# A change to a kernel

A Trainium2 kernel in raw Bass. Each change is traced through the code before it is run; then its result is given, and at the end why.

## The inputs

From the reference program:

~~~python
D_MODEL = 1024
BATCH = 1
SEQ = 512
DEPTH = 1
DEC_BATCH = 1
DEC_SEQ = 64
PAST_LEN = 512
CHUNK = 64
HEAD_DIM = 64
SWA_HEADS = 8
SWA_KV_HEADS = 2
SWA_GROUP = SWA_HEADS // SWA_KV_HEADS
WINDOW = 128
WINDOW_CHUNKS = WINDOW // CHUNK
SB_HEADS = 8
SB_BLOCK = 128
N_BUCKETS = 32
MAX_DISTANCE = 128
D_FF = 4 * D_MODEL
EPS = 1e-6
NEG_INF = -1e30
SWA_Q = SWA_HEADS * HEAD_DIM
SWA_KV = SWA_KV_HEADS * HEAD_DIM
SB_W = SB_HEADS * HEAD_DIM
D_IN = SWA_Q + 2 * SWA_KV + 3 * SB_W + 2 * D_MODEL
SPLITS = (SWA_Q, SWA_Q + SWA_KV, SWA_Q + 2 * SWA_KV, SWA_Q + 2 * SWA_KV + SB_W,
          SWA_Q + 2 * SWA_KV + 2 * SB_W, SWA_Q + 2 * SWA_KV + 3 * SB_W)
kernel_name = "streaming_swa_sink_stickbreak_hybrid_step"
_drawn_inputs = setup_inputs
def setup_inputs(seed: int = 0) -> dict:
    key = jax.random.key(seed)
    ks = jax.random.split(key, 20)
    f = jnp.float32
    def nrm(k, shape, scale):
        return jax.random.normal(k, shape, f) * scale
    swa_cache = min(WINDOW, PAST_LEN)
    return {
        "x_prompt": nrm(ks[0], (BATCH, SEQ, D_MODEL), 1.0),
        "x_sample": nrm(ks[1], (DEC_BATCH, DEC_SEQ, D_MODEL), 1.0),
        "cache_swa_k": nrm(ks[2], (DEPTH, DEC_BATCH, swa_cache, SWA_KV_HEADS, HEAD_DIM), 1.0),
        "cache_swa_v": nrm(ks[3], (DEPTH, DEC_BATCH, swa_cache, SWA_KV_HEADS, HEAD_DIM), 1.0),
        "cache_sb_k": nrm(ks[4], (DEPTH, DEC_BATCH, PAST_LEN, SB_HEADS, HEAD_DIM), 1.0),
        "cache_sb_v": nrm(ks[5], (DEPTH, DEC_BATCH, PAST_LEN, SB_HEADS, HEAD_DIM), 1.0),
        "rel_bias_table": nrm(ks[6], (N_BUCKETS, SWA_HEADS), 0.1),
        "g_norm1": 1.0 + nrm(ks[7], (DEPTH, D_MODEL), 0.05),
        "w_in": nrm(ks[8], (DEPTH, D_MODEL, D_IN), D_MODEL ** -0.5),
        "swa_sinks": nrm(ks[9], (DEPTH, SWA_HEADS), 0.5),
        "w_proj_a": nrm(ks[10], (DEPTH, SWA_Q, D_MODEL), SWA_Q ** -0.5),
        "w_proj_b": nrm(ks[11], (DEPTH, SB_W, D_MODEL), SB_W ** -0.5),
        "w_out": nrm(ks[12], (DEPTH, D_MODEL, D_MODEL), D_MODEL ** -0.5),
        "g_norm2": 1.0 + nrm(ks[13], (DEPTH, D_MODEL), 0.05),
        "w_up": nrm(ks[14], (DEPTH, D_MODEL, D_FF), D_MODEL ** -0.5),
        "w_down": nrm(ks[15], (DEPTH, D_FF, D_MODEL), D_FF ** -0.5),
        "g_final": 1.0 + nrm(ks[16], (D_MODEL,), 0.05),
    }
def setup_inputs(seed=0):
    import zlib
    import numpy as np
    out = dict(_drawn_inputs(seed))
    spreads = {}
    factors = {'cache_sb_k': 2.857, 'rel_bias_table': 8.0, 'swa_sinks': 8.0}
    for name, (base, spread) in spreads.items():
        noise = np.random.default_rng([zlib.crc32(name.encode()), seed]).standard_normal(out[name].shape)
        drawn = base * np.exp(spread * noise) if base else spread * noise
        out[name] = __import__('jax').numpy.asarray(drawn.astype(out[name].dtype))
    for name, factor in factors.items():
        out[name] = (out[name] * factor).astype(out[name].dtype)
    return out
~~~

## The kernel

This version passes the check below. Parts that the changes do not touch are left out, as marked.

~~~python
from contextlib import ExitStack
import numpy as np
import concourse.bass as bass
from concourse import mybir
F32 = mybir.dt.float32
F32R = mybir.dt.float32r
BF16 = mybir.dt.bfloat16
I32 = mybir.dt.int32
ALU = mybir.AluOpType
ACT = mybir.ActivationFunctionType
P = 128
D = 1024
KT = D // P
SEQ, NEW = 512, 64
TOK = SEQ + NEW
# ... lines 16 to 18 left out
HD, SBH, SWH, KVH = 64, 8, 8, 2
# ... lines 20 to 27 left out
NB, RELS = 32, 384
SBW = 1408
KEYS = SEQ + WIN + NEW
def width(t):
    return P if t < TT else NEW
def build(nc, x_prompt, x_sample, cache_swa_k, cache_swa_v, cache_sb_k, cache_sb_v, rel_table, g1, w_in, sinks,
          w_pa, w_pb, w_out, g2, w_up, w_down, gf, consts, onehot, y_prompt, y_sample, p_swa_k, p_swa_v,
          p_sb_k, p_sb_v, s_swa_k, s_swa_v, s_sb_k, s_sb_v):
    with ExitStack() as ctx:
        def sem(name):
            return ctx.enter_context(nc.semaphore(name))
# ... lines 39 to 47 left out
        w_hi = keep("w_hi", [P, 4, KT, P], F32R)
        w_lo = keep("w_lo", [P, 4, KT, P], F32R)
        raw = keep("raw", [P, 2, KT, 2 * P])
# ... lines 51 to 67 left out
        rtok = keep("rtok", [P, 8])
# ... lines 69 to 111 left out
        x_rows = work("x_rows", [P, TT + 1, D], 61952)
        junk = work("junk", [P, D], 82432)
# ... lines 114 to 126 left out
        gf_b = work("gf_b", [P, D], 91136)
        rrep2 = work("rrep2", [P, TT + 1, P], 95232)
        sq_sum = work("sq_sum", [P, TOK], 97792)
        x_out = work("x_out", [P, TT + 1, D], 0)
# ... lines 131 to 145 left out
        ss_ready, ss_out, mean_ready, root_ready, rtok_ready = sem("ss_ready"), sem("ss_out"), sem("mean_ready"), sem("root_ready"), sem("rtok_ready")
# ... lines 147 to 164 left out
        gate_ready, ma_gated = sem("gate_ready"), sem("ma_gated")
        mf_ready, m_hi_ready, m_ready = sem("mf_ready"), sem("m_hi_ready"), sem("m_ready")
        x_back = sem("x_back")
        sq_ready, sq_added, h2_hi_ready, h2_ready = sem("sq_ready"), sem("sq_added"), sem("h2_hi_ready"), sem("h2_ready")
# ... lines 169 to 177 stand in the diff
            return slice(0, WIN + NEW) if t == TT else slice(P, 2 * P) if t == 0 else slice(0, 2 * P)
        def sw_first(t):
            return 2 * P - WIN - NEW if t == TT else 0
        def sample_pT(kb, kn):
# ... lines 182 to 208 left out
            return 6 + (before + steps) // KT if (before + steps) // KT > before // KT else None
        def up_panel(c, n):
            return c * 8 + (50 + n)
        def up_raw(c, n):
# ... lines 213 to 218 stand in the diff
        block = ctx.enter_context(nc.Block())
        @block.sync
        def _(sp_):
            def load(slot, d, view, free):
                if free is not None:
                    sp_.wait_ge(w_lo_ready, free)
                for h in range(2):
                    sp_.dma_start(raw[:, slot, 4 * h:4 * h + 4, :], view(h)).then_inc(raw_in[slot], 16)
# ... lines 227 to 232 left out
            for part in range(2):
                cols = slice(part * D // 2, (part + 1) * D // 2)
                sp_.dma_start(x_rows[:, 0:TT, cols], x_prompt.rearrange("(t p) d -> p t d", p=P)[:, :, cols]).then_inc(x_in[part], 16)
# ... lines 236 to 259 left out
            with sp_.Fori(0, 3) as i:
# ... lines 261 to 265 left out
            for rows, prompt, sample in ((kaR[:, 0, :], p_swa_k, None), (vaR[:, 0, :], p_swa_v, None)):
                sp_.dma_start(prompt, rows).then_inc(stored, 16)
            sp_.dma_start(s_swa_k[0:NEW, :], ckaR[NEW:P, :]).then_inc(stored, 16)
            sp_.dma_start(s_swa_k[NEW:P, :], kaR[0:NEW, 1, :]).then_inc(stored, 16)
            sp_.dma_start(s_swa_v[0:NEW, :], vaR[NEW:P, 1, :]).then_inc(stored, 16)
            sp_.dma_start(s_swa_v[NEW:P, :], vaR[0:NEW, 2, :]).then_inc(stored, 16)
            sp_.wait_ge(stored, 6 * 16)
# ... lines 273 to 279 left out
            for rows, prompt, sample in ((kR, p_sb_k, s_sb_k), (vR, p_sb_v, s_sb_v)):
                sp_.dma_start(prompt.rearrange("(t p) n -> p t n", p=P), rows[:, 0:TT, :]).then_inc(stored, 16)
                sp_.dma_start(sample, rows[0:NEW, TT, :]).then_inc(stored, 16)
            with sp_.Fori(0, 3) as i:
# ... lines 284 to 294 left out
            sp_.dma_start(gf_b[:], gf.unsqueeze(0).to_broadcast([P, D])).then_inc(gf_in, 16)
            def load_up(c, i):
                for h in range(2):
                    sp_.dma_start(raw[:, 1 - i % 2, 4 * h:4 * h + 4, :], w_up.rearrange("(k p) n -> p k n", p=P)
                                  [:, 4 * h:4 * h + 4, bass.ts(c * 4 + i, 256)]).then_inc(raw_in[1 - i % 2], 16)
            def load_down(c, p):
                for h in range(2):
                    sp_.dma_start(raw[:, 1 - p % 2, 4 * h:4 * h + 4, :], w_down.rearrange("(c j two p) n -> c two p j n", two=2, j=4, p=P)
                                  [c, h, :, :, p * 256:(p + 1) * 256]).then_inc(raw_in[1 - p % 2], 16)
            def downs(c):
                for p in range(4):
# ... lines 306 to 312 stand in the diff
                sp_.wait_ge(w_lo_ready, 48 + 2 * i)
                load_up(0, i)
            for c in range(3):
# ... lines 316 to 332 stand in the diff
        def _(pool):
            def split(slot, rs, j, ready):
                pool.wait_ge(w_hi_ready, ready)
                for k in range(0, KT, 4):
                    last = nc.gpsimd.tensor_tensor(w_lo[:, slot, k:k + 4, :], raw[:, rs, k:k + 4, j * P:(j + 1) * P],
                                                   w_hi[:, slot, k:k + 4, :].bitcast(F32), ALU.subtract)
# ... lines 339 to 344 left out
            def stage_low(i, q, done, count):
                pool.wait_ge(done, count)
                pool.wait_ge(kq_hi_ready, i * 2 + (q + 1))
                own, other = slice(q * HD, (q + 1) * HD), slice((1 - q) * HD, (2 - q) * HD)
                nc.gpsimd.tensor_tensor(q_lo[q][own], qkvT[own, i + QB, 0:SEQ], q_hi[q][own].bitcast(F32), ALU.subtract)
                nc.gpsimd.tensor_tensor(k_st[q][other], qkvT[own, i + KB, 0:SEQ], k_st[q][own].bitcast(F32), ALU.subtract)
                nc.gpsimd.tensor_tensor(q_lo[q][other], qkvT[own, i + QB, 0:SEQ], q_hi[q][own].bitcast(F32), ALU.subtract).then_inc(kq_ready, 1)
                pool.wait_ge(kq_ready, i * 2 + (q + 1))
            with pool.Fori(0, 5) as b:
# ... lines 354 to 365 left out
            unit_splits(6)
            with pool.Fori(7, 9) as b:
                unit_splits(b)
            unit_splits(9, stage=False)
# ... lines 370 to 388 stand in the diff
                act.wait_ge(raw_in[1 - j // 2], loads * 32)
                act.wait_ge(tile_out, 2 * panel - 6)
                nc.scalar.activation(w_hi[:, slot4(j), :, :], raw[:, 1 - j // 2, :, (j % 2) * P:(j % 2 + 1) * P],
                                     ACT.Copy).then_inc(w_hi_ready, 1)
            def round_at(n):
                act.wait_ge(raw_in[n // 2 % 2], (n // 4 + 1) * 32)
                act.wait_ge(tile_out, 2 * n - 6)
                nc.scalar.activation(w_hi[:, n % 4, :, :], raw[:, n // 2 % 2, :, (n % 2) * P:(n % 2 + 1) * P], ACT.Copy).then_inc(w_hi_ready, 1)
# ... lines 397 to 402 left out
            def squares(n, t):
                w = width(t)
# ... lines 405 to 412 left out
            for k in range(KT):
                act.wait_ge(xT_ready, k + 1)
                nc.scalar.activation(a_hi[:, k, :], xT[:, k, :], ACT.Copy, scale=gcol[:, k:k + 1]).then_inc(h_hi_ready, 1)
# ... lines 416 to 418 left out
                if k in (3, 5):
                    act.wait_ge(raw_in[0], 32)
                    j = (k - 3) // 2
                    nc.scalar.activation(w_hi[:, j, :, :], raw[:, 0, :, j * P:(j + 1) * P], ACT.Copy).then_inc(w_hi_ready, 1)
            squares(4, 3)
            act.wait_ge(mean_ready, 1)
            nc.scalar.activation(rtok[:, 0:TT + 1], ss[:, 0:TT + 1], ACT.Sqrt).then_inc(root_ready, 1)
            act.preload_act_table_set("natural_log_exp_and_others")
            act.wait_ge(frow_out, 1)
            nc.scalar.activation(frow[:], pan[0:SWH, 1, 0, 0:RELS], ACT.Copy).then_inc(frow_ready, 1)
            act.wait_ge(raw_in[1], 32)
            for j in range(2):
                nc.scalar.activation(w_hi[:, 2 + j, :, :], raw[:, 1, :, j * P:(j + 1) * P], ACT.Copy).then_inc(w_hi_ready, 1)
            def qa_high(f):
                act.wait_ge(tile_taken, 2 * (2 + f) + 2)
                for e in range(2):
                    own = slice(e * HD, (e + 1) * HD)
                    last = nc.scalar.activation(qa_st[own, e, f, :], qkvT[own, QA + f, :], ACT.Copy)
# ... lines 437 to 439 left out
            for e in range(KVH):
                own = slice(e * HD, (e + 1) * HD)
                for half in (slice(0, HD), slice(HD, P)):
                    nc.scalar.activation(ka_hi[half, e, 0:SEQ], qkvT[own, KA, 0:SEQ], ACT.Copy)
                    last = nc.scalar.activation(ka_hi[half, e, SEQ + WIN:], qkvT[own, KA, SEQ:TOK], ACT.Copy)
# ... lines 445 to 450 left out
            def exps(g):
                t, r = SW_ORDER[g % 5], g % 2
                w, ks = width(t), sw_cols(t)
# ... lines 454 to 458 left out
            def normalise(g):
                t, r = SW_ORDER[g % 5], g % 2
                w, ks = width(t), sw_cols(t)
                act.wait_ge(rden_ready, g + 1)
                for e in range(2):
                    last = nc.scalar.activation(s_sw[0:w, r, e, ks], s_sw[0:w, r, e, ks], ACT.Copy, scale=rden[0:w, r, e:e + 1])
                last.then_inc(p_ready, 1)
            def take_pT(g):
                t, r = SW_ORDER[g % 5], g % 2
                act.wait_ge(pT_out, g + 1)
                if t == TT:
                    for kb, kn in ((0, P), (1, NEW)):
                        last = nc.scalar.activation(pT_hi[0:kn, r, 2 * kb:2 * kb + 2, 0:NEW], sample_pT(kb, kn), ACT.Copy)
# ... lines 472 to 494 left out
            for j in range(4):
                act.wait_ge(ckT_out, j + 1)
                nc.scalar.activation(cKT[:, j, :], att[:, 2 + j % 2, :], ACT.Copy).then_inc(ckT_ready, 1)
            round_at(21)
            def take_v_rows(n):
                t = V_ORDER[n]
                act.wait_ge(vrows_out, n + 1)
                nc.scalar.activation(vR[0:width(t), t, :], V_BANKS[n][0:width(t), :], ACT.Copy).then_inc(vrows_ready, 1)
# ... lines 503 to 530 left out
            def stage_high(i, q):
# ... lines 532 to 534 left out
                nc.scalar.activation(q_hi[q][other], qkvT[own, i + QB, 0:SEQ], ACT.Copy).then_inc(kq_hi_ready, 1)
            for u in range(2):
# ... lines 537 to 547 left out
                act.wait_ge(stored, (6 + 4) * 16)
                nc.scalar.activation(ob_hi[u * HD:(u + 1) * HD, :, SEQ:TOK], att[0:HD, 3, 0:4 * NEW].rearrange("p (h n) -> p h n", h=4),
                                     ACT.Copy).then_inc(sbo_hi, 1)
# ... lines 551 to 556 left out
            def sb_pair(i, with_gates=True, stage=True):
                for q in range(2):
# ... lines 559 to 573 left out
                    nc.scalar.activation(ob_hi[own, i, 0:SEQ], att[0:HD, 3, :], ACT.Copy).then_inc(sbo_hi, 1)
                    nc.scalar.activation(ob_lo[own, i, 0:SEQ], att[HD:P, 3, :], ACT.Copy).then_inc(ob_low, 1)
            sb_pair(0, with_gates=False)
            with act.Fori(1, 3) as i:
# ... lines 578 to 580 left out
            for n in range(KT):
                act.wait_ge(mf_ready, n + 1)
                nc.scalar.activation(a_hi[:, proj_tile(n), :], mg[:, n % 2, 1, :], ACT.Copy).then_inc(m_hi_ready, 1)
                if n % 2:
                    round_next(9, n // 2)
            for n in range(KT):
                act.wait_ge(tile_taken, 2 * (first_panel(10) + n) + 2)
                nc.scalar.activation(h_hi[:, n, :], xT[:, n, :], ACT.Copy, scale=gcol[:, KT + n:KT + n + 1]).then_inc(h2_hi_ready, 1)
# ... lines 589 to 591 left out
            def root(n, cols=slice(0, TT + 1)):
                act.wait_ge(mean_ready, n)
                nc.scalar.activation(rtok[:, cols], ss[:, cols], ACT.Sqrt).then_inc(root_ready, 1)
            def round_up(c, n):
                act.wait_ge(raw_in[1 - n // 2 % 2], up_raw(c, n))
                nc.scalar.activation(w_hi[:, slot4(n % 4), :, :], raw[:, 1 - n // 2 % 2, :, (n % 2) * P:(n % 2 + 1) * P], ACT.Copy).then_inc(w_hi_ready, 1)
            def pair_high(c, p, step):
                rs = 1 - p % 2
                if step == 0:
                    act.wait_ge(raw_in[rs], down_raw(c, p))
                    nc.scalar.activation(w_hi[:, 2, :, :], raw[:, rs, :, 0:P], ACT.Copy).then_inc(d_hi, 1)
                elif step == 1:
                    act.wait_ge(sum_ready, c * 16 + (4 * p + 2))
                    nc.scalar.activation(w_hi[:, 3, :, :], S_f[:, 0:2, :, :].rearrange("p s j n -> p (s j) n"), ACT.Copy).then_inc(d_hi, 1)
                elif step == 2:
                    nc.scalar.activation(w_hi[:, 0, 0:4, :], raw[:, rs, 4:8, P:2 * P], ACT.Copy).then_inc(d_hi, 1)
                    act.wait_ge(sum_ready, c * 16 + (4 * p + 3))
                    nc.scalar.activation(w_hi[:, 0, 4:8, :], S_f[:, S_OF["S4"], :, :], ACT.Copy).then_inc(d_hi, 1)
                else:
                    act.wait_ge(sum_ready, c * 16 + (4 * p + 4))
                    nc.scalar.activation(w_hi[:, 1, 0:4, :], S_f[:, S_OF["S3"], :, :], ACT.Copy).then_inc(d_hi, 1)
            def up_tile(c, n, norm=False):
# ... lines 614 to 622 left out
                if n % 2 == 0:
                    nc.scalar.activation(F_hi[:, 0, j, :], up_f[:, 0, 0:HALF], ACT.Copy).then_inc(u_hi_ready, 1)
                else:
                    nc.scalar.activation(F_hi[:, 1:3, j, :], halves(up_f[:, 1, :]), ACT.Copy).then_inc(u_hi_ready, 1)
                    act.wait_ge(t_ready, c * 4 + (j + 1))
                    nc.scalar.activation(F_hi[:, 3:7, j, :], T_f[:], ACT.Copy).then_inc(t_hi_ready, 1)
# ... lines 629 to 638 left out
            with act.Fori(0, 3) as c:
# ... lines 640 to 644 left out
            def square(b, tile, cols, taken_by, added):
                act.wait_ge(taken, TAKEN0 + taken_by)
                if added:
                    act.wait_ge(sq_added, added)
                nc.scalar.activation(sq2[:, b, cols], xT[:, tile, cols], ACT.Square).then_inc(sq_ready, 1)
            for p in range(3):
                if p:
                    for b in range(2):
                        square(b, 2 * p - 2 + b, slice(0, TOK), 7 * (12 + p) - 1 + b, 11 + 2 * p - 4 + b + 1 if p > 1 else None)
                down_pair(3, p)
            for b in range(2):
                square(b, 4 + b, slice(0, TOK), 7 * 15 - 1 + b, 14 + b)
            square(0, 6, EARLY, 7 * 15 + 4, 16)
# ... lines 658 to 673 stand in the diff
            act.wait_ge(y_ready_a, 2)
            act.dma_start(y_prompt[3 * P:4 * P, :], x_out[:, 3, :]).then_inc(stored, 16)
        @block.vector
        def _(dve):
# ... lines 678 to 681 left out
            def constants():
# ... lines 683 to 685 left out
                nc.vector.tensor_scalar(prefix[:], cst[:, 0:P], -1.0, -1.0, ALU.mult, ALU.add)
# ... lines 687 to 691 left out
                nc.vector.tensor_scalar(nsink[:], nsink[:], -1.0, None, ALU.mult).then_inc(consts_ready, 1)
            def h_low(k):
                dve.wait_ge(h_hi_ready, k + 1)
                dve.wait_ge(xT_ready, k + 1)
                nc.vector.scalar_tensor_tensor(out=a_lo[:, k, :], in0=xT[:, k, :], scalar=gcol[:, k:k + 1],
                                               in1=a_hi[:, k, :].bitcast(F32), op0=ALU.mult, op1=ALU.subtract).then_inc(h_ready, 1)
# ... lines 698 to 707 left out
            def token_rms(n, spread=True, cols=slice(0, TT + 1)):
                dve.wait_ge(root_ready, n)
                nc.vector.reciprocal(rtok[:, cols], rtok[:, cols]).then_inc(newton, 1)
                dve.wait_ge(newton, 3 * n - 2)
                nc.vector.scalar_tensor_tensor(out=corr[:, cols], in0=rtok[:, cols], scalar=-0.5, in1=rtok[:, cols],
                                               op0=ALU.mult, op1=ALU.mult).then_inc(newton, 1)
                dve.wait_ge(newton, 3 * n - 1)
                nc.vector.tensor_tensor(corr[:, cols], corr[:, cols], ss[:, cols], ALU.mult).then_inc(newton, 1)
                dve.wait_ge(newton, 3 * n)
                nc.vector.scalar_tensor_tensor(out=rtok[:, cols], in0=corr[:, cols], scalar=1.5, in1=rtok[:, cols],
                                               op0=ALU.add, op1=ALU.mult).then_inc(rtok_ready, 1)
                dve.wait_ge(rtok_ready, n)
                if spread:
                    out = (rrep, rrep2)[n - 1]
                    nc.vector.tensor_copy(out[:], rtok[:, 0:TT + 1].unsqueeze(2).to_broadcast([P, TT + 1, P])).then_inc(rrep_ready, 1)
# ... lines 723 to 726 left out
            nc.vector.tensor_scalar(ss[:, 0:TT + 1], ss[:, 0:TT + 1], 1.0 / D, EPS, ALU.mult, ALU.add).then_inc(mean_ready, 1)
            token_rms(1)
            def take_qkv(panel, tile, buf):
                dve.wait_ge(tile_out, 2 * panel + 2)
                nc.vector.scalar_tensor_tensor(out=halves(qkvT[:, tile, :]), in0=pan_out(buf), scalar=qscale_of(tile),
                                               in1=halves(rms[:]), op0=ALU.mult, op1=ALU.mult).then_inc(tile_taken, 2)
            def qscale_of(tile):
                return qscale[:, bass.ds(tile, 1)] if not isinstance(tile, int) else qscale[:, tile:tile + 1]
            def qa_low(f):
                dve.wait_ge(qa_hi_ready, f + 1)
                for e in range(2):
                    own, other = slice(e * HD, (e + 1) * HD), slice((1 - e) * HD, (2 - e) * HD)
                    last = nc.vector.tensor_tensor(qa_st[other, e, f, :], qkvT[own, QA + f, :], qa_st[own, e, f, :].bitcast(F32), ALU.subtract)
# ... lines 740 to 745 left out
            for n in range(KVH):
                own = slice(n * HD, (n + 1) * HD)
                for half in (slice(0, HD), slice(HD, P)):
                    nc.vector.tensor_tensor(ka_lo[half, n, 0:SEQ], qkvT[own, KA, 0:SEQ], ka_hi[own, n, 0:SEQ].bitcast(F32), ALU.subtract)
                    nc.vector.tensor_tensor(ka_lo[half, n, SEQ + WIN:], qkvT[own, KA, SEQ:TOK], ka_hi[own, n, SEQ + WIN:].bitcast(F32), ALU.subtract)
# ... lines 751 to 754 left out
            for n in range(KVH):
                for half in (slice(0, HD), slice(HD, P)):
                    last = nc.vector.tensor_copy(ka_hi[half, n, SEQ:SEQ + WIN], cache_k[n * HD:(n + 1) * HD])
# ... lines 758 to 786 left out
            def scores(g):
# ... lines 788 to 798 left out
                nc.vector.scalar_tensor_tensor(out=negm[0:w, r, :], in0=mx[0:w, r, :], scalar=-1.0, in1=ns,
                                               op0=ALU.mult, op1=ALU.min).then_inc(negm_ready, 1)
                dve.wait_ge(negm_ready, g + 1)
                nc.vector.tensor_tensor(snk[0:w, r, :], negm[0:w, r, :], ns, ALU.subtract).then_inc(snk_ready, 1)
# ... lines 803 to 820 left out
            def outputs(g):
# ... lines 822 to 828 left out
                for e in range(2):
                    cols = oa_hi[e * HD:(e + 1) * HD, pair, c0:c0 + w]
# ... lines 831 to 853 left out
            dve.wait_ge(stored, 6 * 16)
# ... lines 855 to 871 left out
            def sb_sums(u, order, wid, adds, between=None):
                added = 0
                for n, bank in enumerate(order):
# ... lines 875 to 890 left out
                    nc.vector.tensor_tensor(sp_lo[:, cs], sp[:, cs], sp_hi[:, cs].bitcast(F32), ALU.subtract).then_inc(sp_split, 1)
            for u in range(2):
# ... lines 893 to 900 left out
                dve.wait_ge(stored, (6 + 4) * 16)
                nc.vector.tensor_tensor(ob_lo[u * HD:(u + 1) * HD, :, SEQ:TOK], att[0:HD, 3, 0:4 * NEW].rearrange("p (h n) -> p h n", h=4),
                                        ob_hi[u * HD:(u + 1) * HD, :, SEQ:TOK].bitcast(F32), ALU.subtract).then_inc(sbo_taken, 1)
            def take_gate(i, j):
# ... lines 905 to 908 left out
                nc.vector.tensor_tensor(halves(gate[:, t, :]), pan_out(j % 2), halves(rms[:]), ALU.mult).then_inc(tile_taken, 2)
            def gate_m(t):
                dve.wait_ge(gate_ready, t + 1)
                nc.vector.tensor_tensor(m_a[:, t, :], m_a[:, t, :], gate[:, t, :], ALU.mult).then_inc(ma_gated, 1)
            def take_ob(i, q):
# ... lines 914 to 917 left out
                nc.vector.tensor_tensor(obt[own, :], att[0:HD, 3, :], ob_hi[own, i, 0:SEQ].bitcast(F32), ALU.subtract).then_inc(obt_ready, 1)
# ... lines 919 to 921 left out
            for i in range(4):
                for q in range(2):
# ... lines 924 to 932 left out
                    else:
# ... lines 934 to 936 left out
                        nc.vector.tensor_tensor(v_st[:, :, :, 1, :], v, v_st[:, :, :, 0, :].bitcast(F32), ALU.subtract).then_inc(v_ready, 1)
# ... lines 938 to 940 left out
                    for n, bank in enumerate(PROMPT_ORDER):
                        cs = slice(BANK[bank], BANK[bank] + PROMPT_W[bank])
                        dve.wait_ge(a_hi_ready, w * 3 + (n + 1))
                        nc.vector.tensor_tensor(sp_lo[:, cs], sp[:, cs], sp_hi[:, cs].bitcast(F32), ALU.subtract).then_inc(a_split, 1)
# ... lines 945 to 950 left out
            def m_low(n):
                dve.wait_ge(m_hi_ready, n + 1)
                nc.vector.tensor_tensor(a_lo[:, proj_tile(n), :], mg[:, n % 2, 1, :], a_hi[:, proj_tile(n), :].bitcast(F32),
                                        ALU.subtract).then_inc(m_ready, 1)
            dve.wait_ge(ma_gated, KT)
            dve.wait_ge(gate_ready, 2 * KT)
            for n in range(KT):
                dve.wait_ge(tile_out, 2 * first_panel(9) + n + 1)
                nc.vector.tensor_tensor(halves(mg[:, n % 2, 0, :]), pan_out(n % 2), halves(gate[:, proj_tile(n), :]), ALU.mult).then_inc(tile_taken, 1)
# ... lines 960 to 964 left out
            nc.vector.memset(sq_sum[:], 0.0).then_inc(sq_added, 2)
            dve.wait_ge(x_back, 16)
            for n in range(KT):
# ... lines 968 to 970 left out
                nc.vector.scalar_tensor_tensor(out=h_lo[:, n, :], in0=xT[:, n, :], scalar=gcol[:, KT + n:KT + n + 1],
                                               in1=h_hi[:, n, :].bitcast(F32), op0=ALU.mult, op1=ALU.subtract).then_inc(h2_ready, 1)
                dve.wait_ge(sq_ready, n + 1)
                dve.wait_ge(sq_added, n + 2)
                nc.vector.tensor_tensor(sq_sum[:], sq_sum[:], sq[:, n % 2, :], ALU.add).then_inc(sq_added, 1)
            def mean(n):
                dve.wait_ge(ss_out, n)
                nc.vector.tensor_scalar(ss[:, 0:TT], att[:, 0, 0:TT], 1.0 / D, EPS, ALU.mult, ALU.add)
                nc.vector.tensor_scalar(ss[0:NEW, TT:TT + 1], att[0:NEW, 0, TT:TT + 1], 1.0 / D, EPS, ALU.mult, ALU.add).then_inc(mean_ready, 1)
            mean(1)
            token_rms(2)
            def up_tile(c, n, middle=None):
                j, b, number = n // 2, n % 2, up_panel(c, n)
                dve.wait_ge(tile_out, 2 * number + 2)
                nc.vector.tensor_tensor(halves(up_t[:, b, :]), pan_out(b), halves(rms[:]), ALU.mult).then_inc(tile_taken, 2)
                dve.wait_ge(tile_taken, 2 * number + 2)
                nc.vector.scalar_tensor_tensor(out=up_f[:, b, :], in0=up_t[:, b, :], scalar=0.0, in1=up_t[:, b, :],
                                               op0=ALU.max, op1=ALU.mult).then_inc(uf_ready, 1)
                dve.wait_ge(uf_ready, c * 8 + (n + 1))
                if b == 0:
                    nc.vector.tensor_tensor(T_f[:, 0, :], up_f[:, 0, high], up_f[:, 0, low], ALU.subtract).then_inc(t_part, 1)
                    dve.wait_ge(u_hi_ready, c * 8 + (n + 1))
                    nc.vector.tensor_tensor(F_lo[:, 0, j, :], up_f[:, 0, low], F_hi[:, 0, j, :].bitcast(F32), ALU.subtract).then_inc(forms_ready, 1)
                else:
                    dve.wait_ge(t_part, c * 8 + (2 * j + 1))
                    nc.vector.tensor_tensor(T_f[:, 1, :], up_f[:, 1, high], T_f[:, 0, :], ALU.subtract).then_inc(t_part, 1)
                    nc.vector.tensor_tensor(T_f[:, 2, :], up_f[:, 1, high], up_f[:, 0, high], ALU.subtract)
                    dve.wait_ge(t_part, c * 8 + (2 * j + 2))
                    nc.vector.tensor_tensor(T_f[:, 3, :], T_f[:, 1, :], up_f[:, 1, low], ALU.subtract).then_inc(t_ready, 1)
                    dve.wait_ge(u_hi_ready, c * 8 + (n + 1))
                    nc.vector.tensor_tensor(F_lo[:, 1:3, j, :], halves(up_f[:, 1, :]), F_hi[:, 1:3, j, :].bitcast(F32), ALU.subtract).then_inc(forms_ready, 1)
# ... lines 1002 to 1004 left out
                    nc.vector.tensor_tensor(F_lo[:, 3:7, j, :], T_f[:], F_hi[:, 3:7, j, :].bitcast(F32), ALU.subtract).then_inc(forms_ready, 1)
            def quarter(p, row, col):
                return raw[:, 1 - p % 2, 4 * col:4 * col + 4, row * P:(row + 1) * P]
            def sums_read(c, p, count):
                if p or not isinstance(c, int) or c:
# ... lines 1010 to 1014 left out
            def sum_2(c, p):
                dve.wait_ge(sum_ready, c * 16 + (4 * p + 1))
                nc.vector.tensor_tensor(S_f[:, S_OF["S2"], :, :], S_f[:, S_OF["S1"], :, :], quarter(p, 0, 0), ALU.subtract).then_inc(sum_ready, 1)
            def sum_4(c, p):
                dve.wait_ge(sum_ready, c * 16 + (4 * p + 2))
                sums_read(c, p, 2)
                nc.vector.tensor_tensor(S_f[:, S_OF["S4"], :, :], quarter(p, 0, 1), S_f[:, S_OF["S2"], :, :], ALU.subtract).then_inc(sum_ready, 1)
            def sum_3(c, p):
                sums_read(c, p, 3)
                nc.vector.tensor_tensor(S_f[:, S_OF["S3"], :, :], quarter(p, 0, 0), quarter(p, 1, 0), ALU.subtract).then_inc(sum_ready, 1)
            def low_12(c, p):
# ... lines 1026 to 1031 stand in the diff
            def low_3(c, p):
                dve.wait_ge(d_hi, c * 20 + (5 * p + 5))
                nc.vector.tensor_tensor(w_lo[:, 1, 0:4, :], S_f[:, S_OF["S3"], :, :], w_hi[:, 1, 0:4, :].bitcast(F32), ALU.subtract).then_inc(s_lo, 1)
            def up_phase(c):
                for n in range(8):
# ... lines 1037 to 1046 left out
            low, high = slice(0, HALF), slice(HALF, TOK)
            def take(c, p, product, tile, cols, bank, op=ALU.add, earlier=0):
# ... lines 1049 to 1051 left out
                nc.vector.tensor_tensor(xT[:, tile, cols], xT[:, tile, cols], bank, op).then_inc(taken, 1)
            def take_1(c, p):
                take(c, p, 1, 2 * p, low, pan[:, p % 2, 0, 0:HALF])
            def down_pair(c, p, rows_1=None, rows_2=None, samples=None, adds=None):
# ... lines 1056 to 1062 left out
                def take_5():
                    take(c, p, 5, 2 * p + 1, low, att[:, 0, 0:HALF], op=ALU.subtract)
# ... lines 1065 to 1078 left out
                else:
                    if p < 3:
                        sum_1(c, p + 1)
                    take_1(c, p)
                    if p < 3:
# ... lines 1084 to 1096 stand in the diff
                if p < 3:
                    low_12(c, p + 1)
                if adds:
                    samples()
# ... lines 1101 to 1106 left out
            with dve.Fori(0, 3) as c:
# ... lines 1108 to 1110 left out
            nc.vector.memset(sq_sum[:], 0.0).then_inc(sq_added, 1)
            dve.wait_ge(gf_in, 16)
            def take_rows(p, b):
# ... lines 1114 to 1116 left out
                nc.vector.tensor_tensor(x_out[:, 0:TT, n * P:(n + 1) * P], att[:, 3 - b, :].rearrange("p (t f) -> p t f", t=TT),
                                        gn.unsqueeze(1).to_broadcast([P, TT, P]), ALU.mult).then_inc(xo_ready, 1)
            def take_samples(p):
                dve.wait_ge(xo_out, 3 * p + 3)
                cols = slice(2 * p * P, 2 * p * P + 2 * P)
                nc.vector.tensor_tensor(x_out[0:NEW, TT, cols], att[0:NEW, 3, 0:2 * P], gf_b[0:NEW, cols], ALU.mult).then_inc(xo_ready, 1)
            def add_squares(n, b, cols=slice(0, TOK)):
                dve.wait_ge(sq_ready, KT + n + 1)
                dve.wait_ge(sq_added, 11 + n)
                nc.vector.tensor_tensor(sq_sum[:, cols], sq_sum[:, cols], sq2[:, b, cols], ALU.add).then_inc(sq_added, 1)
# ... lines 1127 to 1137 left out
            take(3, 3, 2, 7, low, att[:, 0, 0:HALF], op=ALU.subtract)
# ... lines 1139 to 1151 left out
            def take_last_rows(half, bank):
                dve.wait_ge(xo_out, 10 + half)
                rows = slice(2 * half, 2 * half + 2)
                nc.vector.tensor_tensor(x_out[:, rows, 6 * P:D], bank.rearrange("p (t f) -> p t f", t=2),
                                        gf_b[:, 6 * P:D].unsqueeze(1).to_broadcast([P, 2, 2 * P]), ALU.mult).then_inc(xo_ready, 1)
            take_last_rows(0, att[:, 3, :])
            dve.wait_ge(ss_out, 2)
# ... lines 1159 to 1164 stand in the diff
            nc.vector.tensor_scalar(ss[0:NEW, TT:TT + 1], att[0:NEW, 1, TT:TT + 1], 1.0 / D, EPS, ALU.mult, ALU.add).then_inc(mean_ready, 1)
            dve.wait_ge(xo_out, 12)
            nc.vector.tensor_tensor(x_out[0:NEW, TT, 6 * P:D], pan[0:NEW, 0, 0, 0:2 * P], gf_b[0:NEW, 6 * P:D], ALU.mult).then_inc(xo_ready, 1)
# ... lines 1168 to 1175 stand in the diff
                for n, (w, x) in enumerate(((wh, xh), (wh, xl), (wl, xh))):
                    for h in range(2):
                        got = nc.tensor.matmul(out[:, h, 0:HALF], w, x[:, h * HALF:(h + 1) * HALF],
                                               start=first and n == 0, stop=last and n == 2)
                return got
            def panel(number, slot, buf, hi, lo, ks=range(KT), part=(0, KT), ready=None, taken=True):
# ... lines 1182 to 1185 left out
                for n in range(*part):
# ... lines 1187 to 1189 left out
                    got = mm3(pan[:, buf, :, :], w_hi[:, slot, k, :], w_lo[:, slot, k, :], hi[:, k, :], lo[:, k, :], n == 0, n == KT - 1)
                if part[1] == KT:
                    got.then_inc(tile_out, 2)
            def half_panel(number, c2, slot, hi, lo, last=None, middle=None):
# ... lines 1194 to 1196 left out
                for k in range(4):
# ... lines 1198 to 1201 left out
                    got = mm3(pan[:, c2, :, :], w_hi[:, slot, 4 * c2 + k, :], w_lo[:, slot, 4 * c2 + k, :], hi[:, k, :], lo[:, k, :], k == 0, k == 3)
                got.then_inc(tile_out, 1)
            pe.wait_ge(ident_in, 16)
            for k in range(KT):
# ... lines 1206 to 1209 left out
                for t in range(TT + 1):
                    n = width(t)
# ... lines 1212 to 1221 left out
            def spread_rms(n, rep):
                pe.wait_ge(rrep_ready, n)
                for t in range(TT + 1):
                    w = width(t)
# ... lines 1226 to 1245 left out
            def scores(g):
# ... lines 1247 to 1252 left out
                for e in range(2):
                    for part in (ka_hi, ka_lo):
                        got = nc.tensor.matmul(att[0:width(t), r, e * 256:(e + 1) * 256], qa_st[:, e, pair, t * P:t * P + width(t)],
# ... lines 1256 to 1411 left out
            with pe.Fori(0, 4) as i:
# ... lines 1413 to 1441 left out
            def feature_sums(n):
                for t in range(TT + 1):
                    w = width(t)
                    got = nc.tensor.matmul(att[0:w, 0, t:t + 1], sq_sum[:, t * P:t * P + w], ones1[:], start=True, stop=True)
# ... lines 1446 to 1454 left out
            def product(out, slot, half, form, part=(0, 4), fresh=True):
                for j in range(*part):
                    k = 4 * half + j
                    acc(out, w_hi[:, slot, k, :], F_hi[:, form, j, :], start=fresh and j == 0)
                    acc(out, w_hi[:, slot, k, :], F_lo[:, form, j, :])
                    got = acc(out, w_lo[:, slot, k, :], F_hi[:, form, j, :], stop=j == 3)
                return got
            def down_pair(c, p, rows_1=None, rows_2=None, samples=None):
# ... lines 1463 to 1473 left out
                    return product(bank_a, 3, 1, 4, fresh=False)
                def p4(*part):
                    return product(att[:, 0, 0:HALF], 0, 0, 6, *part)
                bank_a, bank_c = pan[:, p % 2, 0, 0:HALF], pan[:, p % 2, 1, 0:HALF]
# ... lines 1478 to 1494 stand in the diff
                    forms(11)
                    p2((3, 4)).then_inc(prod_out, 1)
                    forms(12)
                    p5((3, 4)).then_inc(prod_out, 1)
                    was_taken(1)
                    p6().then_inc(prod_out, 1)
                    p4((3, 4)).then_inc(prod_out, 1)
                else:
                    product(bank_a, 2, 0, 0).then_inc(prod_out, 1)
# ... lines 1504 to 1510 stand in the diff
                    p5().then_inc(prod_out, 1)
                    if rows_2:
                        rows_2()
# ... lines 1514 to 1520 stand in the diff
                was_taken(3)
                lows(2)
                product(bank_c, 0, 1, 2, fresh=False).then_inc(prod_out, 1)
                was_taken(4)
                lows(3)
                product(bank_a, 1, 0, 5, fresh=False).then_inc(prod_out, 1)
            with pe.Fori(0, 3) as c:
# ... lines 1528 to 1533 left out
            def x_rows_out(p, b):
                pe.wait_ge(taken, TAKEN0 + 7 * (12 + p) + 6 + b)
                if p:
                    pe.wait_ge(xo_ready, 3 * p)
# ... lines 1538 to 1540 left out
            def x_samples_out(p):
                pe.wait_ge(xo_ready, 3 * p + 1)
# ... lines 1543 to 1551 left out
            def last_low(sem_, n):
                pe.wait_ge(sem_, 3 * 12 + 3 * 3 + n)
            def last_rows(half, bank, tiles=(0, 1)):
                for t in range(2):
                    for b in tiles:
                        got = nc.tensor.transpose(bank[:, (2 * t + b) * P:(2 * t + b + 1) * P], xT[:, 6 + b, (2 * half + t) * P:(2 * half + t + 1) * P], ident[:])
                return got
            def partial_sums(src, ts, bank, start=False, stop=False):
                for n, t in enumerate(ts):
                    w = width(t)
# ... lines 1562 to 1578 stand in the diff
            last_low(s_lo, 3)
            product(last_a, 1, 0, 5, fresh=False).then_inc(prod_out, 1)
            product(last_c, 3, 0, 3, (0, 2))
            last_taken(5)
            pe.wait_ge(xo_ready, 9)
            last_rows(0, att[:, 3, :]).then_inc(xo_out, 1)
# ... lines 1585 to 1594 stand in the diff
            last_taken(7)
            last_rows(1, att[:, 2, :], tiles=(0,)).then_inc(xo_out, 1)
            pe.wait_ge(sq_ready, KT + 10)
            partial_sums(sq2[:, 0, :], (2, 3, 4), 1, stop=True).then_inc(ss_out, 1)
            for b in range(2):
                got = nc.tensor.transpose(pan[0:NEW, 0, 0, b * P:(b + 1) * P], xT[:, 6 + b, SEQ:TOK], ident[:])
            got.then_inc(xo_out, 1)
def bucket_onehot():
    rel = np.arange(RELS) - (2 * P - 1)
    half, exact = NB // 2, NB // 4
    n = np.abs(rel)
    nf = np.maximum(n, 1).astype(np.float32)
    large = exact + (np.log(nf / np.float32(exact)) / np.float32(np.log(128 / exact)) * np.float32(half - exact)).astype(np.int32)
    bucket = np.where(rel > 0, half, 0) + np.where(n < exact, n, np.minimum(large, half - 1))
# ... lines 1609 to 1612 left out
def kernel(**inputs):
# ... lines 1614 to 1617 left out
    arrays = {
        "x_prompt": x["x_prompt"].reshape(SEQ, D), "x_sample": x["x_sample"].reshape(NEW, D),
# ... lines 1620 to 1626 left out
    outs = [("y_prompt", (SEQ, D), (1, SEQ, D)), ("y_sample", (NEW, D), (1, NEW, D)),
# ... lines 1628 to 1637 left out
~~~

## The check

Each version is built for the chip and then run in the instruction-level simulator with its race detector on. The run must end, and the outputs must be finite and agree with the reference within bounds. A version can fail by a data race, a semaphore race, a deadlock, NaN or inf, wrong values, a read of memory that it has not written, or a refusal by the build. The simulator fills memory that was never written with NaN and refuses most reads of bytes that still belong to an earlier tile.

## Change 1, to the kernel above

~~~diff
--- before.py
+++ after.py
@@ -169,9 +169,9 @@
         uf_ready, u_hi_ready = sem("uf_ready"), sem("u_hi_ready")
         t_part, t_ready, t_hi_ready, forms_ready = sem("t_part"), sem("t_ready"), sem("t_hi_ready"), sem("forms_ready")
         sum_ready, d_hi, pair_lo, s_lo = sem("sum_ready"), sem("d_hi"), sem("pair_lo"), sem("s_lo")
+        quarter_lo = sem("quarter_lo")
         prod_out, taken = sem("prod_out"), sem("taken")
         xo_out, xo_ready, gf_in, y_ready_v, y_ready_a = sem("xo_out"), sem("xo_ready"), sem("gf_in"), sem("y_ready_v"), sem("y_ready_a")
-        y_ready_p = sem("y_ready_p")
         zero_ready, newton = sem("zero_ready"), sem("newton")
         stored = sem("stored")
         def sw_cols(t):
@@ -213,6 +213,10 @@
             return (c * 4 + (13 + (n // 2 + 1) // 2)) * 32
         def down_raw(c, p):
             return (c * 4 + (15 + (p + 1) // 2)) * 32
+        def quarter_low(c, p, n):
+            if p == 0 or (isinstance(c, int) and c == 3):
+                return pair_lo, c * 3 + (3 * p + n)
+            return quarter_lo, c * 6 + (2 * p - 2 + (1, 1, 2)[n - 1])
         TAKEN0 = 14
         EARLY, LATE = slice(0, 2 * P), slice(2 * P, TOK)
         S_OF = {"S1": 0, "S2": 1, "S4": 2, "S3": 3}
@@ -306,7 +310,7 @@
                     if p < 2:
                         sp_.wait_ge(w_lo_ready, up_panel(c, 5 + 2 * p) + 1)
                     else:
-                        sp_.wait_ge(pair_lo, c * 12 + (3 * (p - 2) + 3))
+                        sp_.wait_ge(*quarter_low(c, p - 2, 3))
                         sp_.wait_ge(sum_ready, c * 16 + (4 * (p - 2) + 4))
                     load_down(c, p)
             for i in range(4):
@@ -316,17 +320,19 @@
                 downs(c)
                 for i in range(4):
                     if i < 2:
-                        sp_.wait_ge(pair_lo, c * 12 + (3 * (i + 2) + 3))
+                        sp_.wait_ge(*quarter_low(c, i + 2, 3))
                         sp_.wait_ge(sum_ready, c * 16 + (4 * (i + 2) + 4))
                     else:
                         sp_.wait_ge(w_lo_ready, up_panel(c + 1, 2 * i - 3) + 1)
                     load_up(c + 1, i)
             downs(3)
-            sp_.wait_ge(y_ready_p, 1)
+            sp_.wait_ge(y_ready_v, 1)
+            sp_.dma_start(y_prompt[P:2 * P, :], x_out[:, 1, :]).then_inc(stored, 16)
+            sp_.wait_ge(y_ready_a, 1)
             sp_.dma_start(y_prompt[0:P, :], x_out[:, 0, :]).then_inc(stored, 16)
-            sp_.wait_ge(y_ready_v, 1)
+            sp_.wait_ge(y_ready_v, 2)
             sp_.dma_start(y_prompt[2 * P:3 * P, :], x_out[:, 2, :]).then_inc(stored, 16)
-            sp_.wait_ge(y_ready_v, 2)
+            sp_.wait_ge(y_ready_v, 3)
             sp_.dma_start(y_sample, x_out[0:NEW, TT, :]).then_inc(stored, 16)
             sp_.wait_ge(stored, (6 + 4 + TT + 1) * 16)
         @block.gpsimd
@@ -370,19 +376,22 @@
             with pool.Fori(10, 12) as b:
                 for j in range(4):
                     split(slot4(j), 1 - j // 2, j % 2, first_panel(b) + j + 1)
-            with pool.Fori(0, 4) as c:
+            def up_splits(c):
                 for n in range(8):
                     split(slot4(n % 4), 1 - n // 2 % 2, n % 2, up_panel(c, n) + 1)
-                for p in range(4):
-                    rs = 1 - p % 2
-                    pool.wait_ge(d_hi, c * 20 + (5 * p + 1))
-                    for half in (slice(0, 4), slice(4, KT)):
-                        nc.gpsimd.tensor_tensor(w_lo[:, 2, half, :], raw[:, rs, half, 0:P], w_hi[:, 2, half, :].bitcast(F32), ALU.subtract).then_inc(pair_lo, 1)
-                    pool.wait_ge(d_hi, c * 20 + (5 * p + 3))
-                    nc.gpsimd.tensor_tensor(w_lo[:, 0, 0:4, :], raw[:, rs, 4:8, P:2 * P], w_hi[:, 0, 0:4, :].bitcast(F32), ALU.subtract).then_inc(pair_lo, 1)
-            pool.wait_ge(rtok_ready, 3)
-            pool.wait_ge(xo_ready, 10)
-            nc.gpsimd.tensor_scalar(x_out[:, 0, :], x_out[:, 0, :], rtok[:, 0:1], None, ALU.mult).then_inc(y_ready_p, 1)
+            def quarter_splits(c, p):
+                rs = 1 - p % 2
+                pool.wait_ge(d_hi, c * 20 + (5 * p + 1))
+                for half in (slice(0, 4), slice(4, KT)):
+                    nc.gpsimd.tensor_tensor(w_lo[:, 2, half, :], raw[:, rs, half, 0:P], w_hi[:, 2, half, :].bitcast(F32), ALU.subtract).then_inc(pair_lo, 1)
+                pool.wait_ge(d_hi, c * 20 + (5 * p + 3))
+                nc.gpsimd.tensor_tensor(w_lo[:, 0, 0:4, :], raw[:, rs, 4:8, P:2 * P], w_hi[:, 0, 0:4, :].bitcast(F32), ALU.subtract).then_inc(pair_lo, 1)
+            with pool.Fori(0, 3) as c:
+                up_splits(c)
+                quarter_splits(c, 0)
+            up_splits(3)
+            for p in range(4):
+                quarter_splits(3, p)
         @block.scalar
         def _(act):
             def round_w(panel, j, loads):
@@ -658,16 +667,14 @@
             square(1, 7, EARLY, 7 * 15 + 5, 17)
             square(1, 7, LATE, 7 * 15 + 6, None)
             root(3, slice(0, 2))
-            square(0, 6, LATE, 7 * 15 + 7, None)
+            def scale(t, cols):
+                return nc.scalar.activation(x_out[:, t, cols], x_out[:, t, cols], ACT.Copy, scale=rtok[:, t:t + 1])
             act.wait_ge(rtok_ready, 3)
             act.wait_ge(xo_ready, 10)
-            def scale(t, cols):
-                return nc.scalar.activation(x_out[:, t, cols], x_out[:, t, cols], ACT.Copy, scale=rtok[:, t:t + 1])
-            scale(1, slice(0, D // 2))
+            scale(0, slice(0, D // 2))
+            square(0, 6, LATE, 7 * 15 + 7, None)
+            scale(0, slice(D // 2, D)).then_inc(y_ready_a, 1)
             root(4, slice(2, TT + 1))
-            scale(1, slice(D // 2, D)).then_inc(y_ready_a, 1)
-            act.wait_ge(y_ready_a, 1)
-            act.dma_start(y_prompt[P:2 * P, :], x_out[:, 1, :]).then_inc(stored, 16)
             act.wait_ge(rtok_ready, 4)
             act.wait_ge(xo_ready, 12)
             scale(3, slice(0, D)).then_inc(y_ready_a, 1)
@@ -1026,6 +1033,12 @@
                 dve.wait_ge(d_hi, c * 20 + (5 * p + 2))
                 nc.vector.tensor_tensor(w_lo[:, 3, :, :], S_f[:, 0:2, :, :].rearrange("p s j n -> p (s j) n"), w_hi[:, 3, :, :].bitcast(F32),
                                         ALU.subtract).then_inc(s_lo, 1)
+            def low_1(c, p):
+                dve.wait_ge(d_hi, c * 20 + (5 * p + 1))
+                nc.vector.tensor_tensor(w_lo[:, 2, :, :], raw[:, 1 - p % 2, :, 0:P], w_hi[:, 2, :, :].bitcast(F32), ALU.subtract).then_inc(quarter_lo, 1)
+            def low_2(c, p):
+                dve.wait_ge(d_hi, c * 20 + (5 * p + 3))
+                nc.vector.tensor_tensor(w_lo[:, 0, 0:4, :], raw[:, 1 - p % 2, 4:8, P:2 * P], w_hi[:, 0, 0:4, :].bitcast(F32), ALU.subtract).then_inc(quarter_lo, 1)
             def low_4(c, p):
                 dve.wait_ge(d_hi, c * 20 + (5 * p + 4))
                 nc.vector.tensor_tensor(w_lo[:, 0, 4:8, :], S_f[:, S_OF["S4"], :, :], w_hi[:, 0, 4:8, :].bitcast(F32), ALU.subtract).then_inc(s_lo, 1)
@@ -1084,13 +1097,18 @@
                         sum_2(c, p + 1)
                     low_4(c, p)
                     take_2()
+                    if not (isinstance(c, int) and c == 3):
+                        low_2(c, p)
                     low_3(c, p)
                     if rows_1:
                         rows_1()
                     take_3()
                     take_4()
+                own_lows = not (isinstance(c, int) and c == 3)
                 if p < 3:
                     sum_4(c, p + 1)
+                    if own_lows:
+                        low_1(c, p + 1)
                 if rows_2:
                     rows_2()
                 take_5()
@@ -1159,6 +1177,11 @@
             nc.vector.tensor_scalar(ss[:, 0:2], att[:, 0, 0:2], 1.0 / D, EPS, ALU.mult, ALU.add).then_inc(mean_ready, 1)
             token_rms(3, spread=False, cols=slice(0, 2))
             take(3, 3, 7, 6, high, last_c, earlier=3)
+            def scale_rows(t):
+                w = width(t)
+                nc.vector.tensor_scalar(x_out[0:w, t, :], x_out[0:w, t, :], rtok[0:w, t:t + 1], None, ALU.mult).then_inc(y_ready_v, 1)
+            dve.wait_ge(xo_ready, 10)
+            scale_rows(1)
             take_last_rows(1, att[:, 2, :])
             dve.wait_ge(ss_out, 3)
             nc.vector.tensor_scalar(ss[:, 2:TT], att[:, 1, 2:TT], 1.0 / D, EPS, ALU.mult, ALU.add)
@@ -1168,8 +1191,7 @@
             token_rms(4, spread=False, cols=slice(2, TT + 1))
             dve.wait_ge(xo_ready, 12)
             for t in (2, 4):
-                w = width(t)
-                nc.vector.tensor_scalar(x_out[0:w, t, :], x_out[0:w, t, :], rtok[0:w, t:t + 1], None, ALU.mult).then_inc(y_ready_v, 1)
+                scale_rows(t)
         @block.tensor
         def _(pe):
             def mm3(out, wh, wl, xh, xl, first, last):
@@ -1478,17 +1500,17 @@
                 if p < 2:
                     pe.wait_ge(tile_taken, 2 * up_panel(c, 6 + p) + 2)
                 was_taken(-7)
-                pe.wait_ge(pair_lo, c * 12 + (3 * p + 1))
+                pe.wait_ge(*quarter_low(c, p, 1))
                 if p == 0:
                     for j in range(4):
                         forms(3 * j + 1)
                         got = product(bank_a, 2, 0, 0, (j, j + 1))
                     got.then_inc(prod_out, 1)
                     was_taken(-5)
-                    pe.wait_ge(pair_lo, c * 12 + (3 * p + 2))
+                    pe.wait_ge(*quarter_low(c, p, 2))
                     p2((0, 3))
                     was_taken(-2)
-                    pe.wait_ge(pair_lo, c * 12 + (3 * p + 3))
+                    pe.wait_ge(*quarter_low(c, p, 3))
                     p4((0, 3))
                     lows(1)
                     p5((0, 3))
@@ -1504,7 +1526,7 @@
                     if rows_1:
                         rows_1()
                     was_taken(-5)
-                    pe.wait_ge(pair_lo, c * 12 + (3 * p + 2))
+                    pe.wait_ge(*quarter_low(c, p, 2))
                     p2().then_inc(prod_out, 1)
                     was_taken(-8)
                     lows(1)
@@ -1514,7 +1536,7 @@
                     was_taken(1)
                     p6().then_inc(prod_out, 1)
                     was_taken(-2)
-                    pe.wait_ge(pair_lo, c * 12 + (3 * p + 3))
+                    pe.wait_ge(*quarter_low(c, p, 3))
                     p4().then_inc(prod_out, 1)
                     if samples:
                         samples()
@@ -1562,17 +1584,17 @@
                     got = acc(att[0:w, bank, t:t + 1], src[:, t * P:t * P + w], ones1[:], start=start and n == 0, stop=stop)
                 return got
             last_taken(-7)
-            last_low(pair_lo, 1)
+            pe.wait_ge(*quarter_low(3, 3, 1))
             product(last_a, 2, 0, 0).then_inc(prod_out, 1)
             x_rows_out(2, 0)
             last_taken(-2)
-            last_low(pair_lo, 3)
+            pe.wait_ge(*quarter_low(3, 3, 3))
             product(att[:, 0, 0:HALF], 0, 0, 6).then_inc(prod_out, 1)
             last_taken(1)
             last_low(s_lo, 1)
             product(last_a, 3, 1, 4, fresh=False).then_inc(prod_out, 1)
             x_rows_out(2, 1)
-            last_low(pair_lo, 2)
+            pe.wait_ge(*quarter_low(3, 3, 2))
             product(att[:, 1, 0:HALF], 2, 1, 1).then_inc(prod_out, 1)
             x_samples_out(2)
             last_taken(3)
@@ -1585,10 +1607,10 @@
             product(last_c, 3, 0, 3, (2, 4)).then_inc(prod_out, 1)
             pe.wait_ge(sq_added, 19)
             partial_sums(sq_sum, (0, 1), 0, start=True, stop=True).then_inc(ss_out, 1)
+            partial_sums(sq_sum, (2, 3, 4), 1, start=True)
             last_taken(6)
             last_low(s_lo, 2)
             product(last_c, 0, 1, 2, fresh=False).then_inc(prod_out, 1)
-            partial_sums(sq_sum, (2, 3, 4), 1, start=True)
             pe.wait_ge(sq_ready, KT + 9)
             partial_sums(sq2[:, 1, :], (2, 3, 4), 1)
             last_rows(1, att[:, 2, :], tiles=(1,))
~~~

### Trace

1. The hunks, in order.
 - Semaphores: adds `quarter_lo`, drops `y_ready_p`.
 - Adds `quarter_low(c, p, n)`, which maps (c, p, n) to `pair_lo` or `quarter_lo`.
 - Sync: gates on reloads of `raw` for down and up panels change; final stores reordered.
 - Pool: three loop trips do eight up splits and pair 0 only; trip 3 does all four pairs; the output scaling of row tile 0 goes.
 - Scalar: scales tile 0 in halves, with `square(0, 6, LATE...)` between; tile 1 and its DMA go.
 - Vector: adds `low_1` and `low_2` on `w_lo` slots 2 and 0, placed in `down_pair`; adds `scale_rows(1)`.
 - Tensor: waits use `quarter_low`; the partial sums of `sq_sum` for tiles 2 to 4 into `att` bank 1 move ahead of `last_taken(6)` and a product.

2. Pool counts on `pair_lo`. Each of c = 0, 1, 2 adds 3, so pair 0 gives c*3+1..3: 1..3, 4..6, 7..9. Then c = 3 gives 10..21. `quarter_low` returns c*3+3p+n: (0,0,1)=1, (2,0,3)=9, (3,0,1)=10, (3,3,1)=19, (3,3,3)=21. Every value names the intended increment.

3. Vector counts on `quarter_lo`. `low_1(c, p + 1)` runs in `down_pair(c, p)` for p = 0..2, and `low_2(c, p)` sits in an `else` branch. Its `if` is left out; the Tensor side splits on `if p == 0`, and the `if p < 3` tests in the branch fit p = 1..3. For c = 0 the order is low_1(1)=1, low_2(1)=2, low_1(2)=3, low_2(2)=4, low_1(3)=5, low_2(3)=6. `c * 6 + (2 * p - 2 + (1, 1, 2)[n - 1])` gives 1,1,2 / 3,3,4 / 5,5,6. For c = 2 it ends at 18. One engine increments, so no other increment can meet a wait.

4. Do both halves of slot 2 exist when n = 2 maps to the same count as n = 1? `low_1` writes `w_lo[:, 2, :, :]`, all eight k rows, in one instruction. One increment covers both products.

5. c = 3: in Sync `c` is a Python int, and `downs(3)` takes `quarter_low(3, 0, 3)` = 12 and `(3, 1, 3)` = 15 on `pair_lo`. Vector and Tensor loops pass a register for c below 3, so `isinstance(c, int) and c == 3` is false there and true in the tail. Vector skips its own lows exactly where Pool does them.

6. Reload of `raw`. Down panel p = 2 overwrites the half read for pair 0 and waits `pair_lo` c*3+3 and `sum_ready`. Panel p = 3 waits `quarter_lo` c*6+2, which follows low_1(1) and low_2(1) in Vector order. Scalar's reads of the same bytes precede `d_hi`, on which those lows wait. Up loads i = 0 and 1 wait pairs 2 and 3: c*6+4 and c*6+6. Nothing reads `raw` after its gate.

7. Who protects `w_lo` slot 2 when Vector overwrites what Pool wrote? PE waits `pair_lo` before its pair 0 products, and `prod_out` follows them. Vector's `low_1(c, 1)` waits `d_hi` at c*20+6, which Scalar raises after overwriting `w_hi` slot 2. Its gate against PE's reads is left out in `down_pair` on Scalar, yet Pool relied on that same `d_hi` for the same reads of `w_lo`. The order now runs Pool, PE, Scalar, Vector. In the reverse direction, the next trip's Pool split waits `w_hi_ready`, which Scalar raises after overwriting a `w_hi` slot whose old contents PE consumed together with `w_lo`. The omitted gate must name that PE read; the printed lines show no hole.

8. Can the inserted Vector waits close a cycle? Middle trip p = 1: `low_4` waits d_hi 5p+4, so `low_2`'s 5p+3 is already met. `take_2` precedes `low_2`; PE issues the slot 2 first product, then `p2()` as product 2, before `p4()` asks for `quarter_low(c, p, 3)`. `take_5` reads `att[:, 0, 0:HALF]`, the p4 bank, and lies after `low_2`. So take_2 does not need p4, and low_2 comes in time.

9. `low_1(c, p + 1)` comes before `take_5`. It needs Scalar's step 0 of the next pair, whose data need `raw` (already read by `sum_1(c, p + 1)`) and slot 2 free after p2. PE's p2 does not wait on this pair's take 5. Scalar's earlier step 3 needs `sum_3`, and `low_3(c, p)` already waited on its d_hi 5p+5. The exact Scalar interleaving is left out; nothing printed makes a cycle. For p = 3 no low_1 is issued.

10. Legality: both new subtractions have Vector operands in SBUF starting at partition 0 with matching shapes ([P,8,P] and [P,4,P]). The quadrant hang described by the Trainium skill in "VectorE: DVE Perf Modes" needs different start quadrants, which is absent.

11. PSUM: partial sums into `att` bank 1 now start before take 6. Product `att[:, 1, 0:HALF]`, form 1, had to be taken first. Squares of tile 6 EARLY wait take 4 and tile 7 EARLY take 5, so both low halves are final by take 5, and form 1 is a low half product. PE passed `last_taken(5)` and `sq_added` 19. Vector therefore no longer reads bank 1; the interleaved product goes to `last_c`, whose start flag touches another bank. "PSUM — Partial Sum Buffer" in the Trainium skill limits the clearing to the written bank and quadrants, so the open group survives.

12. Is `sq_sum` LATE complete at that point? After the memset `sq_added` is 11; n = 0..7 lift it to 19, and the full-column additions are the earlier ones. Tiles 7 and 6 LATE enter through `sq2` rows, waited at KT+9 and KT+10.

13. Output tail. `scale_rows(1)` needs `x_out[:, 1, :]`: nine earlier increments plus `take_last_rows(0)` give `xo_ready` 10, waited. It needs rtok column 1, covered by `rtok_ready` inside `token_rms(3)`. Scalar writes only tile 0, and root 4 writes columns 2 on. `take_last_rows(1)` touches tiles 2 and 3.

14. Scalar waits rtok 3 and xo 10 before the last square. Vector reaches both without `sq_ready` KT+10, and take 7 follows token_rms(3). PE then gets KT+10, ss_out 3 comes, mean 4, root 4. No cycle.

15. Stores: `y_ready_v` 1, 2, 3 match tiles 1, 2 and the sample; `y_ready_a` 1 is tile 0 and 2 is tile 3. Five y stores remain (four Sync, one Scalar), so `stored` reaches 15*16. The second scale of tile 0 follows the first in the strict FIFO, so its increment covers both halves.

16. Weighing: no fault stands. The riskiest new access is Vector writing `w_lo` slots 2 and 0 between Pool's writes, closed by `dve.wait_ge(d_hi, c * 20 + (5 * p + 1))` and the +3 form. The remaining doubt is Scalar's omitted interleaving. The forecast is a pass.

Verdict before the run: it passes the check (chance of passing: 83 in 100).

### Result

The version passed the check.

## Why change 1 passed

A near version deadlocked:

~~~text
DeadlockException: Deadlock detected!
simulate(): machine quiescent with 35 timeline(s) still parked — deadlock:
  core 0 I-1980: parked on SemWait { wait: SyncWait { sync_type: semaphore, id: 205, ant_name: Some("taken"), wait_mode: sem_ge_imm, wait_value: Some(123), wait_reg: None }, receive_overhead_ns: 4 }
  core 0 I-3894: parked on SemWait { wait: SyncWait { sync_type: semaphore, id: 204, ant_name: Some("prod_out"), wait_mode: sem_ge_imm, wait_value: Some(106), wait_reg: None }, receive_overhead_ns: 7 }
[cut]
~~~

From that version to this one:

~~~diff
--- before.py
+++ after.py
@@ -1585,9 +1585,9 @@
                 return got
             last_taken(-7)
-            last_low(pair_lo, 1)
+            pe.wait_ge(*quarter_low(3, 3, 1))
             product(last_a, 2, 0, 0).then_inc(prod_out, 1)
             x_rows_out(2, 0)
             last_taken(-2)
-            last_low(pair_lo, 3)
+            pe.wait_ge(*quarter_low(3, 3, 3))
             product(att[:, 0, 0:HALF], 0, 0, 6).then_inc(prod_out, 1)
             last_taken(1)
@@ -1595,5 +1595,5 @@
             product(last_a, 3, 1, 4, fresh=False).then_inc(prod_out, 1)
             x_rows_out(2, 1)
-            last_low(pair_lo, 2)
+            pe.wait_ge(*quarter_low(3, 3, 2))
             product(att[:, 1, 0:HALF], 2, 1, 1).then_inc(prod_out, 1)
             x_samples_out(2)
~~~

After the change Pool raises `pair_lo` by 3 in each of three loop trips and by 12 in the tail, 21 in all. The old tail helper waits `3 * 12 + 3 * 3 + n`, which is 46 for n = 1. The place most easily broken was therefore the unrolled last pair on the Tensor queue. `pe.wait_ge(*quarter_low(3, 3, 1))` asks for 3*3 + 9 + 1 = 19, and the other two waits ask for 21 and 20, all of which Pool reaches.

The near version kept `last_low(pair_lo, 1)`. The message does not print that wait, but the arithmetic fits it. Fifteen earlier pairs of seven products bring `prod_out` to 105. The printed wait for 106 is for the first product of the last pair, which stands behind the unreachable 46. The printed wait `taken` >= 123 is 14 + 7*15 + 4, the `square(0, 6, EARLY, 7 * 15 + 4, 16)` of Scalar, starved behind it. The rule comes from the code: a wait must not ask for more than the increments that remain. `last_low(s_lo, ...)` stays valid because the diff leaves the existing `s_lo` increments alone.

The trace in hindsight. Step 2 decided it: it counted `pair_lo` to 21 and placed (3,3,1) at 19 and (3,3,3) at 21. It did not compute the 46 of the old tail wait, which the near version kept and Pool never reaches.

Step 13 is false in "Scalar writes only tile 0": Scalar also runs `scale(3, slice(0, D))`. That does not touch tile 1, so its conclusion holds. Step 11 is false where it gives the interleaved product a start flag: `product(last_c, 0, 1, 2, fresh=False)` sets none, since `start=fresh and j == 0` is false. It can therefore clear no bits at all, and the conclusion holds.

Steps 3, 7 and 9 rested partly on left-out lines: the branch that holds `low_2`, the Scalar gate before `w_hi` slot 2 is overwritten, and the Scalar interleaving. The pass settles these for the simulator's check. On a chip they are not run.

To carry over. When a change moves some increments of a semaphore to another one, recount the total that remains and test every absolute wait against it, the hand-unrolled tail with its own count helper included.
